# A change to a kernel

A Trainium2 kernel in raw Bass. Each change is traced through the code before it is run; then its result is given, and at the end why.

## The inputs

From the reference program:

~~~python
D_MODEL = 1024
BATCH = 1
SEQ = 256
DEPTH = 1
CTX_LEN = 256
GRID_W = 64
EPS = 1e-6
N_MOD = 6
GDN_HEADS = 8
GDN_HEAD_DIM = 128
GDN_WIDTH = GDN_HEADS * GDN_HEAD_DIM
GDN_CHUNK = 64
CONV_SIZE = 3
GLA_HEADS = 4
GLA_KEY_DIM = D_MODEL // 2
GLA_VALUE_DIM = D_MODEL
GLA_DK = GLA_KEY_DIM // GLA_HEADS
GLA_DV = GLA_VALUE_DIM // GLA_HEADS
GLA_GATE_RANK = 16
GLA_GATE_NORMALIZER = 16.0
GLA_CHUNK = 64
N_EXPERTS = 32
TOP_K = 4
D_EXPERT = D_MODEL
SWIGLU_LIMIT = 7.0
SWIGLU_ALPHA = 1.702
MOE_BLOCK = 128
IN_SPLITS = (GDN_WIDTH, GDN_WIDTH, GDN_WIDTH, GDN_WIDTH, 2 * GDN_HEADS, 2 * GDN_HEADS,
             GLA_KEY_DIM, GLA_KEY_DIM, GLA_VALUE_DIM, GLA_VALUE_DIM, 2 * GLA_GATE_RANK, 2 * D_MODEL)
D_IN = 4 * GDN_WIDTH + 4 * GDN_HEADS + 2 * GLA_KEY_DIM + 2 * GLA_VALUE_DIM + 2 * GLA_GATE_RANK + 2 * D_MODEL
F32 = jnp.float32
_first_inputs = first_inputs
_narrow_inputs = first_inputs
DEPTH_2 = 2
N_META = 16
A_HEAD_DIM = 64
A_W = D_MODEL // 2
IDX_HEADS = 8
def setup_inputs(seed=0):
    out = dict(first_inputs(seed))
    for name, value in second_inputs(seed + 1).items():
        if name != "x":
            out[name + "_2"] = value
    return out
def setup_inputs(seed=0):
    import zlib
    import numpy as np
    out = dict(_drawn_inputs(seed))
    spreads = {}
    factors = {'diff_lambda_2': 4.054}
    for name, (base, spread) in spreads.items():
        noise = np.random.default_rng([zlib.crc32(name.encode()), seed]).standard_normal(out[name].shape)
        drawn = base * np.exp(spread * noise) if base else spread * noise
        out[name] = jnp.asarray(drawn.astype(out[name].dtype))
    for name, factor in factors.items():
        out[name] = (out[name] * factor).astype(out[name].dtype)
    return out
~~~

## The kernel

This version passes the check below. Parts that the changes do not touch are left out, as marked.

~~~python
import contextlib
import math
import concourse.bass as bass
import numpy as np
from concourse import mybir
from concourse.alu_op_type import AluOpType as ALU
F32 = mybir.dt.float32
FR = mybir.dt.float32r
U32 = mybir.dt.uint32
ACT = mybir.ActivationFunctionType
AX = mybir.AxisListType
P = 128
D = 1024
KT = D // P
CTX, LAT = 256, 256
TOK = CTX + LAT
EPS = 1e-6
C = 64
NT = TOK // P
GDN_H, GLA_H = 8, 4
LEVELS = 7
# ... lines 22 to 38 left out
K_ID, K_ONE, K_BLK = 0, 128, 256
# ... lines 40 to 48 left out
K_N = K_QUAD + Q
HP = P // 2
# ... lines 51 to 84 left out
        for lv in range(LEVELS - 1):
# ... lines 86 to 93 left out
    cs = np.stack([np.tile(np.cos(ang), (4, 1)), np.tile(np.sin(ang), (4, 1))], 1).astype(np.float32)
# ... lines 95 to 123 left out
def stage(nc, names, held=()):
    with contextlib.ExitStack() as ctx:
        sems = [ctx.enter_context(nc.semaphore(n)) for n in names.split()]
# ... lines 127 to 131 left out
            def _(dve):
                for s in every[0::4]:
                    dve.sem_clear(s)
            @block.scalar
            def _(act):
                for s in every[1::4]:
                    act.sem_clear(s)
            @block.tensor
            def _(pe):
                for s in every[2::4]:
                    pe.sem_clear(s)
            @block.sync
            def _(sp):
                for s in every[3::4]:
                    sp.sem_clear(s)
# ... lines 147 to 149 left out
        def _(dve):
            for s in sems[0::4]:
                dve.sem_clear(s)
        @block.scalar
        def _(act):
            for s in sems[1::4]:
                act.sem_clear(s)
        @block.tensor
        def _(pe):
            for s in sems[2::4]:
                pe.sem_clear(s)
        @block.sync
        def _(sp):
            for s in sems[3::4]:
                sp.sem_clear(s)
def rsqrt_stage(nc, tag, ps, src, tiles, n, width, ones, sq, rinv, mean_of, eps=EPS):
    with stage(nc, f"{tag}_sq {tag}_sum {tag}_var {tag}_std {tag}_inv") as (block, squared, summed, var, std, inv):
        @block.vector
        def _(dve):
            for k in range(tiles):
                dve.tensor_tensor(sq[:, k, :n], src(k), src(k), ALU.mult).then_inc(squared, 1)
            dve.wait_ge(summed, 1)
            dve.tensor_scalar(rinv, ps[:, :n], 1.0 / mean_of, eps, ALU.mult, ALU.add).then_inc(var, 1)
            dve.wait_ge(std, 1)
            dve.reciprocal(rinv, rinv).then_inc(inv, 1)
        @block.tensor
        def _(pe):
            for k in range(tiles):
                pe.wait_ge(squared, k + 1)
                ins = pe.matmul(ps[:, :n], ones, sq[:, k, :n], start=(k == 0), stop=(k == tiles - 1))
            ins.then_inc(summed, 1)
        @block.scalar
        def _(act):
            act.wait_ge(var, 1)
            act.activation(rinv, rinv, ACT.Sqrt).then_inc(std, 1)
def both_types(ctx, nc, name, shape):
    with nc.sbuf_tensor(name, shape, F32) as plain:
        pass
    return plain, ctx.enter_context(nc.sbuf_tensor(f"{name}_r", shape, FR))
class Split:
    def __init__(self, raw, lo, hi, xs):
        self.raw, self.lo, self.hi, self.xs = raw, lo, hi, xs
    @classmethod
    def alloc(cls, ctx, nc, name, n):
        raw, lo = both_types(ctx, nc, f"{name}_raw", [P, KT, 8 * P])
        hi = ctx.enter_context(nc.sbuf_tensor(f"{name}_hi", [P, RING_HI, 8 * P], FR))
        xs = ctx.enter_context(nc.sbuf_tensor(f"{name}_xs", [P, RING_HI, 2, n], FR))
        return cls(raw, lo, [hi[:, i, :] for i in range(RING_HI)], xs)
def split_project(nc, tag, ps, buf, wview, blocks, tiles, rhs, n, evac):
    cols = tiles * P
    raw, lo, hi, xs = buf.raw, buf.lo, buf.hi, buf.xs
    loads = " ".join(f"{tag}_load{k}" for k in range(KT))
    with stage(nc, f"{tag}_used {tag}_mm {tag}_out {tag}_hi {tag}_lo {loads}") as (block, used, done, taken, his, los, *loaded):
        @block.sync
        def _(sp):
            with sp.Fori(0, blocks) as b:
                for k in range(KT):
                    sp.wait_ge(used, b * KT + (k + 1))
                    sp.dma_start(raw[:, k, :cols], wview(b, k)).then_inc(loaded[k], 16)
        @block.scalar
        def _(act):
            with act.Fori(0, blocks) as b:
                for k in range(KT):
                    act.wait_ge(loaded[k], b * 16 + 16)
                    act.wait_ge(used, b * KT + (k + 1 + KT - RING_HI))
                    act.activation(xs[:, k % RING_HI, 0, :n], rhs(b, k), ACT.Copy).then_inc(his, 1)
                    act.activation(hi[k % RING_HI][:, :cols], raw[:, k, :cols], ACT.Copy).then_inc(his, 1)
        @block.tensor
        def _(pe):
            pe.sem_inc(used, KT)
            with pe.Fori(0, blocks) as b:
                for k in range(KT):
                    pe.wait_ge(los, b * 2 * KT + 2 * (k + 1))
                    x_hi, x_lo = xs[:, k % RING_HI, 0, :n], xs[:, k % RING_HI, 1, :n]
                    for m in range(tiles):
                        w_hi = hi[k % RING_HI][:, m * P:(m + 1) * P]
                        w_lo = lo[:, k, m * P:(m + 1) * P]
                        if k == 0:
                            pe.wait_ge(taken, b * tiles + (m + 1))
                        pe.matmul(ps[m][:, :n], w_hi, x_hi, start=(k == 0), stop=False)
                        pe.matmul(ps[m][:, :n], w_hi, x_lo, start=False, stop=False)
                        ins = pe.matmul(ps[m][:, :n], w_lo, x_hi, start=False, stop=(k == KT - 1))
                        if k == KT - 1:
                            ins.then_inc(done, 1)
                    if k < KT - 1:
                        ins.then_inc(used, 1)
                pe.wait_ge(done, b * tiles + tiles)
                pe.sem_inc(used, 1)
        @block.vector
        def _(dve):
            def rest(b, k):
                dve.wait_ge(his, b * 2 * KT + 2 * (k + 1))
                dve.tensor_tensor(xs[:, k % RING_HI, 1, :n], rhs(b, k), xs[:, k % RING_HI, 0, :n].bitcast(F32),
                                  ALU.subtract).then_inc(los, 1)
                dve.tensor_tensor(lo[:, k, :cols], raw[:, k, :cols], hi[k % RING_HI][:, :cols].bitcast(F32),
                                  ALU.subtract).then_inc(los, 1)
            def take(b):
                for m in range(tiles):
                    dve.wait_ge(done, b * tiles + (m + 1))
                    evac(dve, ps[m], m, b).then_inc(taken, 1)
            dve.sem_inc(taken, tiles)
            for k in range(AHEAD):
                rest(0, k)
            if blocks > 1:
                with dve.Fori(0, blocks - 1) as b:
                    for k in range(AHEAD, KT):
                        rest(b, k)
                    for k in range(AHEAD):
                        rest(b + 1, k)
                    take(b)
            for k in range(AHEAD, KT):
                rest(blocks - 1, k)
            take(blocks - 1)
RING_HI = 4
# ... lines 264 to 266 left out
def build(nc, a, out):
    with contextlib.ExitStack() as ctx:
        def sb(name, shape, c=ctx, dt=F32):
            return c.enter_context(nc.sbuf_tensor(name, shape, dt))
        ps = Banks(ctx.enter_context(nc.psum_tensor("banks", [P, 8, 512], F32)))
        con = sb("con", [P, K_N])
        vec = sb("vec", [P, 8 * P])
        xT = sb("xT", [P, KT, LAT])
        modT = sb("modT", [P, 48, 2])
        metaT = sb("metaT", [P, KT, META])
        cs = sb("cs", [P, KT, 2])
        rows_stored = ctx.enter_context(nc.semaphore("bias_rows_stored"))
        wba_in = ctx.enter_context(nc.semaphore("wba_in"))
        lr_in = ctx.enter_context(nc.semaphore("lr_in"))
        head0_in = ctx.enter_context(nc.semaphore("gla_w0"))
        ident, ones = con[:, K_ID:K_ID + P], con[:, K_ONE:K_ONE + P]
        ring = ctx.enter_context(contextlib.ExitStack())
        with contextlib.ExitStack() as mix:
            hT, hT_lo = both_types(mix, nc, "hT", [P, KT, TOK])
            wba = sb("wba", [P, KT, 32], mix)
            wg = sb("wg", [3 * 16, GLA_H * P], mix)
            with nc.sbuf_tensor("lrT", [3 * 16, TOK], F32) as lrT:
                pass
            spare = sb("mg_spare", [P, TOK], mix, FR)
            yaT = sb("yaT", [P, GDN_H, LAT], mix)
            with contextlib.ExitStack() as early:
                first = First(early, nc, hT_lo)
# ... lines 294 to 300 stand in the diff
        ring.close()
        second(nc, a, ps, con, vec, xT, metaT, rows_stored, ident, ones, out)
class First:
    def __init__(self, ctx, nc, hT_lo):
        def sb(name, shape, dt=F32):
            return ctx.enter_context(nc.sbuf_tensor(name, shape, dt))
        self.gcon = sb("gcon", [P, G_N])
        self.rowc = sb("rowc", [P, 2, 2 * GDN_H])
        with nc.sbuf_tensor("hot2", [32, 2 * T2], F32) as self.hot, nc.sbuf_tensor("rel2", [32, 12], F32) as self.rel:
            pass
        self.XT = sb("XT", [P, 2, 3 * P])
        with nc.sbuf_tensor("meta_tok", [META, D], F32) as self.meta:
            pass
        self.X = sb("X", [P, 2, NT, P])
        with nc.sbuf_tensor("tokens", [P, NT, D], F32) as self.tokens:
            pass
        self.hT_hi, self.hT_lo = sb("hT_hi", [P, KT, TOK], FR), hT_lo
        with nc.sbuf_tensor("lw0", [P, KT, 6 * P], F32) as self.head0:
            pass
        self.w_raw, self.w_lo = both_types(ctx, nc, "gdn_w", [P, 4, KT, P])
        self.w_hi = sb("gdn_w_hi", [P, W_HI, KT, P], FR)
        self.w_ready = ctx.enter_context(nc.semaphore("ba_w"))
        self.hot_in = ctx.enter_context(nc.semaphore("ba_hot"))
        self.loaded = [ctx.enter_context(nc.semaphore(f"gdn_w{n}")) for n in range(4)]
# ... lines 325 to 327 left out
W_HI = 3
def prepare(nc, a, ps, con, vec, xT, modT, cs, hT, wba, wba_in, first, ident, ones):
    with contextlib.ExitStack() as ctx:
        def sb(name, shape):
            return ctx.enter_context(nc.sbuf_tensor(name, shape, F32))
# ... lines 333 to 335 left out
        sq = hT
# ... lines 337 to 362 left out
        mod_in = [ctx.enter_context(nc.semaphore(f"mod_in{k}")) for k in range(KT)]
        def quarter(g):
            return slice(g * Q, (g + 1) * Q)
# ... lines 366 to 371 left out
            def _(sp):
                sp.dma_start(con[:, :], a["k_con"]).then_inc(con_in, 16)
                sp.dma_start(tokens[:, 0:2, :], a["ctx"].rearrange("a (t p) d -> p (a t) d", p=P)).then_inc(tok_in, 16)
                sp.dma_start(tokens[:, 2:4, :], a["x"].rearrange("a (t p) d -> p (a t) d", p=P)).then_inc(tok_in, 16)
                for k in range(KT):
                    sp.dma_start(ring[:, k, :], a["w_mod"][0][k * P:(k + 1) * P, 0:4 * 512]).then_inc(mod_in[k], 16)
                sp.dma_start(wba[:, :, :], a["w_in"][0, :, COL_BETA:COL_BETA + 32].rearrange("(k p) n -> p k n", p=P)).then_inc(wba_in, 16)
                for n in range(4):
                    first.load(sp, a, 0, n)
                for d, (al, dt) in enumerate((("a_log_f", "dt_bias_f"), ("a_log_b", "dt_bias_b"))):
                    for n, x in enumerate((al, dt)):
                        sp.dma_start(first.rowc[:, n, d * GDN_H:(d + 1) * GDN_H], a[x].broadcast_to([P, GDN_H])).then_inc(first.w_ready, 16)
                sp.dma_start(first.gcon[:, :], a["k_gdn"]).then_inc(first.w_ready, 16)
                sp.dma_start(first.hot[:, :], a["k_hot"]).then_inc(first.hot_in, 16)
                sp.dma_start(first.rel[:, :], a["rel_bias_2"]).then_inc(first.hot_in, 16)
                sp.dma_start(first.meta[:, :], a["meta_2"]).then_inc(first.hot_in, 16)
            @block.gpsimd
            def _(pool):
                pool.memset(pairs[:, :, :], 0.0).then_inc(latent, 1)
                pool.wait_ge(tok_v, KT)
                pool.tensor_copy(xT[:, :, :], allT[:, :, CTX:TOK]).then_inc(latent, 1)
# ... lines 393 to 488 left out
def gdn(nc, a, ps, con, vec, hT, yaT, metaT, wba, wba_in, wg, lrT, lr_in, head0_in, first, rows_stored, ident, ones):
    w_in = a["w_in"]
    H = GDN_H
    with contextlib.ExitStack() as ctx:
        def sb(name, shape):
            return ctx.enter_context(nc.sbuf_tensor(name, shape, F32))
        def sems(names):
            return [ctx.enter_context(nc.semaphore(f"gdn_{n}")) for n in names.split()]
# ... lines 497 to 516 left out
        qT = sb("qT", [P, LAT])
# ... lines 518 to 532 left out
        gcon, hot, rel, meta, rowc, loaded, XT, X = first.gcon, first.hot, first.rel, first.meta, first.rowc, first.loaded, first.XT, first.X
        w_raw, w_lo, w_hi, hT_hi, hT_lo = first.w_raw, first.w_lo, first.w_hi, first.hT_hi, first.hT_lo
# ... lines 535 to 557 left out
        def rows_of(g):
            return slice(g * HP, (g + 1) * HP)
        TILES = [(t, g, b) for t in range(2) for g, b in ((0, 0), (1, 1), (0, 1), (1, 0))]
        eye = gcon[:, G_EYE:G_EYE + HP].unsqueeze(1).broadcast_to([P, NT, HP])
        (k_mm, v_mm, q_mm, z_mm, k_tr, q_tr, v_tr, kT_mm, qT_mm, gram_mm, qk_mm, m_tr, x_mm, up_mm, w_mm, u_mm,
         ws_mm, su_mm, o_mm, f_tr) = sems(
            "k_mm v_mm q_mm z_mm k_tr q_tr v_tr kT_mm qT_mm gram_mm qk_mm m_tr x_mm up_mm w_mm u_mm ws_mm su_mm o_mm f_tr")
        (k_in, v_in, q_in, z_in, silu_k, silu_v, silu_q, silu_z, dec_ex, attd_ex, eg_ex, x_sb, w_sb, squared, std,
         v_sb, kT_sb, qT_sb, o_sb) = sems(
            "k_in v_in q_in z_in silu_k silu_v silu_q silu_z dec_ex attd_ex eg_ex x_sb w_sb squared std v_sb kT_sb qT_sb o_sb")
        (conv, m_v, tt_v, var_v, rin_v, k_v, q_v, on_v, vn_v, s_v, att_v, qg_v, y_v) = sems(
# ... lines 569 to 575 stand in the diff
        part = kT
        def quarter(g):
            return slice(g * Q, (g + 1) * Q)
        NL = LEVELS - 1
        K_AT = ((0, 1), (2, 3), (4,), (5,), (6,), (7,))
        def w_round(act, h, n):
            u = 4 * h + n
            act.wait_ge(loaded[n], 16 * (h + 1))
            if u >= W_HI:
                act.wait_ge((k_mm, v_mm, q_mm, z_mm)[(u - W_HI) % 4], (u - W_HI) // 4 + 1)
            act.activation(w_hi[:, u % W_HI, :, :], w_raw[:, n, :, :], ACT.Copy).then_inc(w_hi_a, 1)
        def w_rest(dve, h, n):
            u = 4 * h + n
            dve.wait_ge(w_hi_a, u + 1)
            dve.tensor_tensor(w_lo[:, n, :, :], w_raw[:, n, :, :], w_hi[:, u % W_HI, :, :], ALU.subtract).then_inc(w_lo_v, 1)
        def project(pe, h, n, out, lo, ks):
            u = 4 * h + n
            for k in ks:
# ... lines 594 to 597 left out
                hi = w_hi[:, u % W_HI, k, :]
# ... lines 599 to 678 left out
        with nc.Block(no_gpsimd_drain=True) as block:
# ... lines 680 to 814 left out
            def _(sp):
                gates_sp(sp)
                for h in range(2, H):
                    for n, used in enumerate((k_mm, v_mm, q_mm, z_mm)):
                        sp.wait_ge(used, h)
                        first.load(sp, a, h, n)
                    i = 2 * (h - 2)
                    sp.wait_ge(brow_v, 2)
                    sp.dma_start(a["bias_rows"][:, i:i + 2, :].rearrange("p h s -> h p s"),
                                 brow[i:i + 2, :].unsqueeze(1).broadcast_to([2, P, 2 * T2])).then_inc(rows_stored, 16)
                sp.wait_ge(z_mm, H)
                load_head0(sp, w_in, first.head0, head0_in)
                sp.wait_ge(rows_stored, 16 * (H - 2))
            @block.tensor
            def _(pe):
# ... lines 830 to 845 left out
                for s in range(-1, H + 1):
                    if s == 0:
                        pe.wait_ge(brow_v, 3)
                    if live(s):
# ... lines 850 to 858 left out
                        for lv in range(1, LEVELS):
# ... lines 860 to 891 left out
                            for d in range(2):
                                pe.wait_ge(x_sb, 2 * NL * s + 2 * (lv - 1) + d + 1)
                                if last:
                                    for t in range(NT):
                                        at0 = (t // 2 + 1) * P + d * HP
# ... lines 897 to 899 left out
                                else:
                                    for t, g, b in TILES:
                                        at0 = t * (P + HP) + HP + g * HP
# ... lines 903 to 906 left out
                    if live(s + 2) and not live(s):
                        pe.wait_ge(z_in, s + 2)
                        project(pe, s + 2, 0, ps[6][:, :], 0, range(KT)).then_inc(k_mm, 1)
                    if live(s):
                        for d in range(2):
                            pe.wait_ge(tt_v, 2 * LEVELS * s + 2 * NL + d + 1)
# ... lines 913 to 919 left out
                                ins = pe.matmul(ps[2 + d][:, t * P:(t + 1) * P], Tt[:, d, t, :], vb[:, d, t, :],
                                                start=(t == 0), stop=True, skip_group_check=True)
# ... lines 922 to 930 stand in the diff
                            pe.wait_ge(ready, s + 2)
                            if n == 2 and live(s) and live(s + 2):
                                pe.wait_ge(row_act, 2 * (s + 2) + 2)
                            for t in range(lo, NT):
                                ins = pe.transpose(ps[b][:, (t - lo) * P:(t - lo + 1) * P], acc[:, n, t * P:(t + 1) * P], ident)
# ... lines 936 to 938 left out
                    for i in range(KT):
                        if live(s + 2):
                            ins = project(pe, s + 2, 1, ps[6][:, :], 0, (i,))
                            if i == KT - 1:
                                ins.then_inc(v_mm, 1)
# ... lines 944 to 1085 left out
            def _(dve):
# ... lines 1087 to 1090 left out
                for s in range(-1, H + 1):
                    if live(s):
                        for lv in range(LEVELS):
# ... lines 1094 to 1106 left out
                            if lv == 0:
# ... lines 1108 to 1111 left out
                                for d in range(2):
                                    dve.tensor_tensor(att[:, d, :, :], tiled(ps[7][:, LAT:TOK], 2), attd[:, d, :, :],
# ... lines 1114 to 1116 left out
                                for d in range(2):
                                    dve.tensor_tensor(qg[:, d, :], qT[:, :], eg[:, d, :], ALU.mult).then_inc(qg_v, 1)
                            if live(s + 1):
# ... lines 1120 to 1129 stand in the diff
                    def new_rows(i):
                        if live(s):
                            for d in range(2):
# ... lines 1133 to 1242 left out
                        pool.tensor_tensor(kd[:, d, :, :], ktok[:, :, :], over(EREST, d, h), ALU.mult).then_inc(kd_p, 1)
        clear_all(nc, (k_mm, v_mm, q_mm, z_mm, k_tr, q_tr, v_tr, kT_mm, qT_mm, gram_mm, qk_mm, m_tr, x_mm, up_mm, w_mm, u_mm,
                       ws_mm, su_mm, o_mm, f_tr, k_in, v_in, q_in, z_in, silu_k, silu_v, silu_q, silu_z, dec_ex, attd_ex, eg_ex,
# ... lines 1246 to 1295 stand in the diff
                sp.dma_start(wh[h % 2][:, :, at0:at0 + width], w_in[0, :, h * width + col:(h + 1) * width + col]
                             .rearrange("(k p) n -> p k n", p=P)).then_inc(loaded[h % 2], 16)
        steps = [[(0, 0), (0, 1), (1, 0), (1, 1), (2, 0), (2, 1), (3, 0), (3, 1)],
                 [(1, 1), (1, 0), (0, 1), (0, 0), (3, 1), (3, 0), (2, 1), (2, 0)]]
# ... lines 1300 to 1330 stand in the diff
                                pe.wait_ge(silu_a, 2 * (h - 1) + d + 1)
# ... lines 1332 to 1365 stand in the diff
                        for t in range(NT):
                            ins = pe.transpose(ps[d][:, t * P:(t + 1) * P],
                                               e4[:, d, 2 * t:2 * t + 2, :].rearrange("p c i -> p (c i)"), ident)
                        ins.then_inc(tr_mm, 1)
                    for d in range(2):
                        for t in range(2):
                            ins = pe.matmul(ps[2 + d][:, t * P:(t + 1) * P],
                                            e2[:, d, 2 * t:2 * t + 2, :].rearrange("p c i -> p (c i)"),
                                            e1[:, d, 2 * t:2 * t + 2, :].rearrange("p c i -> p (c i)"), start=True, stop=True)
                        ins.then_inc(gram_mm, 1)
                def turned(h):
                    pe.wait_ge(n_v, h + 1)
                    for t in range(2):
                        for e in range(2):
                            ins = pe.transpose(ps[4][:, e * LAT + t * P:e * LAT + (t + 1) * P], otok[:, t, e * P:(e + 1) * P], ident)
# ... lines 1381 to 1397 left out
                for h in range(GLA_H):
                    for i in range(8):
                        for d in range(2):
                            t, half = steps[d][i]
# ... lines 1402 to 1411 left out
                        if i >= 4:
                            places = []
                            for d in range(2):
                                t, half = steps[d][i]
# ... lines 1416 to 1427 left out
                        if h + 1 < GLA_H:
                            project(h + 1, i)
                        elif i == 0:
                            late_sum()
                        elif i == 3:
# ... lines 1433 to 1435 left out
                    if h + 1 < GLA_H:
                        inside(h + 1)
                        project(h + 1, 8)
                turned(GLA_H - 1)
            @block.vector
# ... lines 1441 to 1449 stand in the diff
                        else:
                            dve.wait_ge(mod_v, n)
                            dve.scalar_tensor_tensor(mod_sum[:, g, :], w, scale, mod_sum[:, g, :], ALU.mult, ALU.add).then_inc(mod_v, 1)
                def decay(h, part):
                    if part == 0:
                        for d in range(2):
# ... lines 1456 to 1458 left out
                            c = V_GLAB + d * GLA_H + h
                            dve.tensor_scalar(z[:, d, :], ps[6 + d][:, :], vec[:, c:c + 1], None, ALU.add).then_inc(z_v, 1)
                    elif part == 1:
                        dve.wait_ge(z_v, 2 * h + 2)
                        dve.scalar_tensor_tensor(lns[:, :, :], z[:, :, :], -1.0, z[:, :, :], ALU.mult, ALU.min).then_inc(lns_v, 1)
# ... lines 1464 to 1537 left out
                def state(h, i):
                    for d in range(2):
                        t, half = steps[d][i]
# ... lines 1541 to 1556 left out
                def norm(h, part):
# ... lines 1558 to 1563 left out
                    elif part == 1:
                        dve.wait_ge(sq_a, h + 1)
                        dve.tensor_scalar(oinv[:, :], osum[:, :], 1.0 / DV, EPS, ALU.mult, ALU.add).then_inc(var_v, 1)
                    elif part == 2:
                        dve.wait_ge(std_a, h + 1)
                        dve.reciprocal(oinv[:, :], oinv[:, :]).then_inc(inv_v, 1)
                        dve.wait_ge(inv_v, h + 1)
                        dve.tensor_tensor(otok[:, :, :], otok[:, :, :], oinv[:, :].unsqueeze(2).broadcast_to([P, 2, DV]),
                                          ALU.mult).then_inc(n_v, 1)
                    else:
                        dve.wait_ge(turn_mm, h + 1)
                        dve.wait_ge(silu_a, 2 * h + 2)
                        for e in range(2):
# ... lines 1577 to 1582 stand in the diff
                dve.memset(keep[:, :].rearrange("p (c i) -> p c i", i=C)[:, :, 0:1], 0.0)
                for part in range(8):
                    decay(0, part)
                for h in range(GLA_H):
                    for i in range(8):
                        if i < 7:
                            state(h, i)
                        if h and i == 0:
                            norm(h - 1, 0)
                        if h and 1 <= i < 4:
# ... lines 1593 to 1603 stand in the diff
                                              vec[:, V_BMOD + 2 * KT:V_BMOD + 6 * KT].rearrange("p (n g m) -> p n g m", n=2, g=4), ALU.add)
                for part in range(4):
                    norm(GLA_H - 1, part)
            @block.scalar
            def _(act):
                def root(h):
                    act.wait_ge(o_v, 2 * h + 2)
                    for t in range(2):
                        ins = act.activation(sq[:, t, :], otok[:, t, :], ACT.Square, accum_out=osum[:, t:t + 1])
# ... lines 1613 to 1618 stand in the diff
                    act.wait_ge(lns_v, h + 1)
# ... lines 1620 to 1638 stand in the diff
        self.w_gu, self.w_down = a["w_gu"][0], a["w_down"][0]
        self.raw = [ctx.enter_context(nc.sbuf_tensor(f"moe_raw{u}", [P, 16 * P], F32, side="right")) for u in range(EARLY_UNITS)]
        self.wr = ctx.enter_context(nc.sbuf_tensor("wr", [P, KT, E_N], F32, side="right"))
        self.br = ctx.enter_context(nc.sbuf_tensor("br", [P, E_N], F32, side="right"))
        self.wr_in = ctx.enter_context(nc.semaphore("r_w"))
        self.loaded = [ctx.enter_context(nc.semaphore(f"unit_in{u}")) for u in range(UNITS)]
    def load(self, sp, n):
        ph, e, q = self.order[n]
        if ph == "d":
            sp.dma_start(self.raw[n % UNITS][:, :].rearrange("p (k n) -> p k n", k=2),
                         self.w_down[e, q * 2 * P:(q + 1) * 2 * P, :].rearrange("(k p) n -> p k n", p=P)).then_inc(self.loaded[n % UNITS], 16)
        else:
            sp.dma_start(self.raw[n % UNITS][:, :], self.w_gu[e, q * P:(q + 1) * P, :]).then_inc(self.loaded[n % UNITS], 16)
def merge(nc, a, ps, hT, yaT, ybT, xT, modT, spare, units):
    W, RING, HIS = 4 * P, 12, 8
# ... lines 1654 to 1659 left out
    with contextlib.ExitStack() as ctx:
        def sb(name, shape, dt=F32):
            return ctx.enter_context(nc.sbuf_tensor(name, shape, dt))
        raw, rest = zip(*(both_types(ctx, nc, f"mg_raw{u}", [P, W]) for u in range(RING)))
        hi = [sb(f"mg_hi{u}", [P, W], FR) for u in range(HIS - 1)] + [spare]
# ... lines 1665 to 1678 left out
            def _(sp):
                for n, (ph, h, k) in enumerate(U):
                    if n >= RING:
                        sp.wait_ge(used, n - RING + 1)
                    w = {"gate": a["w_in"][0][:, COL_GATE:], "outa": a["w_out_a"][0], "outb": a["w_out_b"][0], "outm": a["w_out"][0]}[ph]
                    sp.dma_start(raw[n % RING][:, :], w[k * P:(k + 1) * P, h * W:(h + 1) * W]).then_inc(loaded[n % RING], 16)
                sp.dma_start(units.wr[:, :, :], a["w_router"][0].rearrange("(k p) n -> p k n", p=P)).then_inc(units.wr_in, 16)
                sp.dma_start(units.br[:, :], a["b_router"].broadcast_to([P, E_N])).then_inc(units.wr_in, 16)
                for n in range(EARLY_UNITS):
                    units.load(sp, n)
# ... lines 1689 to 1811 left out
UNITS, OVER_UNITS, LATE_UNITS, EARLY_UNITS = 18, 12, 3, 6
# ... lines 1813 to 1823 left out
def experts(nc, a, ps, con, vec, xT, modT, ident, ones, units):
    RMAX = LAT // SLOTS
    NJ = RMAX * E_N
    order, raw, loaded = units.order, units.raw, units.loaded
    place = {unit: n for n, unit in enumerate(order)}
    w_gu, w_down = a["w_gu"][0], a["w_down"][0]
    with contextlib.ExitStack() as ctx:
        def sb(name, shape, dt=F32):
            return ctx.enter_context(nc.sbuf_tensor(name, shape, dt))
# ... lines 1833 to 1838 left out
        with contextlib.ExitStack() as early:
            def tmp(name, shape, dt=F32):
                return early.enter_context(nc.sbuf_tensor(name, shape, dt))
# ... lines 1842 to 1911 left out
        with stage(nc, names, held=[*loaded, wr_in]) as (block, hot, gath, x_out, used, gu_out, turned, t_free, glu, clip,
                                               sig, act_ready, slots, s_out, y_out, bd_in,
                                               r_squared, norm_sum, r_var, r_std, h_ready, l_sum, l_sb, logits, h_tok, exps, ranks, h_act,
                                               gate_t, on_dve, scat, o_hot, o_gath, o_x_out,
                                               o_used, o_gu_out, o_turned, o_t_free, o_glu, o_sig, o_act_ready,
                                               o_gcol, o_gt_mm, o_gt_out, o_y_out, o_sc_mm, o_added, o_act_v, o_squared, o_summed, o_var, o_settled, out_act,
# ... lines 1918 to 2262 left out
            def _(sp):
                sp.dma_start(bd, a["b_down"][0]).then_inc(bd_in, 16)
                for n in range(EARLY_UNITS, UNITS - LATE_UNITS):
                    units.load(sp, n)
                sp.wait_ge(on_dve, marks["end"])
                for n in range(UNITS - LATE_UNITS, UNITS):
                    units.load(sp, n)
                for n in range(UNITS, len(order)):
                    sp.wait_ge(used, n - UNITS + 1)
                    units.load(sp, n)
                some = flag_of(sp)
                sp.wait_ge(res, KT)
                further_sp(sp, some)
# ... lines 2276 to 2432 left out
    first = l < DEPTH2 - 1
# ... lines 2434 to 2437 left out
    t, br, _, ms = group
# ... lines 2439 to 2449 left out
    rest = [(2, s) for s in range(8, IX_STEPS)]
# ... lines 2451 to 2488 left out
    part = table([(l, i, h) for l in range(DEPTH2) for i, g in enumerate(GR[l]) for h in range(len(passes(g)))])
# ... lines 2490 to 2516 left out
        def sb(name, shape, dt=F32, c=ctx):
            return c.enter_context(nc.sbuf_tensor(name, shape, dt))
        hT = sb("h2", [P, KT, T2])
        big = sb("big2", [P, 4 * KT, T2])
        cat = sb("cat", [P, KT, T2])
        cs = sb("cs2", [P, 2, T2])
# ... lines 2523 to 2527 left out
        raw, rest = zip(*(both_types(ctx, nc, f"w2_raw{u}", [P, UNIT2]) for u in range(RING2)))
        hi = [sb(f"w2_hi{u}", [P, UNIT2], FR) for u in range(HI2)]
# ... lines 2530 to 2533 left out
        at0 = sb("ret_at0", [META, 4, T2])
# ... lines 2535 to 2562 left out
        sq, fin = big[:, 0:KT, 0:LAT], big[:, KT:2 * KT, 0:LAT]
# ... lines 2564 to 3526 left out
~~~

## The check

Each version is built for the chip and then run in the instruction-level simulator with its race detector on. The run must end, and the outputs must be finite and agree with the reference within bounds. A version can fail by a data race, a semaphore race, a deadlock, NaN or inf, wrong values, a read of memory that it has not written, or a refusal by the build. The simulator fills memory that was never written with NaN and refuses most reads of bytes that still belong to an earlier tile.

## Change 1, to the kernel above

~~~diff
--- before.py
+++ after.py
@@ -294,7 +294,7 @@
                 prepare(nc, a, ps, con, vec, xT, modT, cs, hT, wba, wba_in, first, ident, ones)
                 gdn(nc, a, ps, con, vec, hT, yaT, metaT, wba, wba_in, wg, lrT, lr_in, head0_in, first, rows_stored, ident, ones)
             ybT = sb("ybT", [P, KT, LAT], mix)
-            gla(nc, a, ps, con, vec, hT, ybT, modT, cs, wg, lrT, lr_in, first.head0, head0_in, ident, ones)
+            gla(nc, a, ps, con, vec, hT, ybT, modT, cs, wg, lrT, lr_in, first, head0_in, ident, ones)
             units = Units(ring, nc, a)
             merge(nc, a, ps, hT, yaT, ybT, xT, modT, spare, units)
         experts(nc, a, ps, con, vec, xT, modT, ident, ones, units)
@@ -569,7 +569,7 @@
             "conv m_v tt_v var_v rin_v k_v q_v on_v vn_v s_v att_v qg_v y_v")
         (dec_p, attd_p, inc_p, eye_p, vb_p, kbg_p, kd_p, diag_a) = sems("dec_p attd_p inc_p eye_p vb_p kbg_p kd_p diag_a")
         w_hi_a, w_lo_v, h_hi_a, h_lo_v = sems("w_hi_a w_lo_v h_hi_a h_lo_v")
-        h_back, lr_sum, lr_sb, lr_mm = sems("h_back lr_sum lr_sb lr_mm")
+        lr_sum, lr_sb, lr_mm = sems("lr_sum lr_sb lr_mm")
         c = Count(None, conv)
         def live(h):
             return 0 <= h < H
@@ -922,9 +922,10 @@
                             ins.then_inc(u_mm, 1)
                     if s == H - 1:
                         pe.wait_ge(lr_in, 48)
-                        pe.wait_ge(h_back, KT)
                         for k in range(KT):
-                            ins = pe.matmul(ps[4][quarter(k % 4), :], wba[:, k, :], hT[:, k, :], start=(k < 4), stop=(k >= 4))
+                            pe.matmul(ps[4][quarter(k % 4), :], wba[:, k, :], hT_hi[:, k, :].bitcast(F32), start=(k < 4), stop=False)
+                        for k in range(KT):
+                            ins = pe.matmul(ps[4][quarter(k % 4), :], wba[:, k, :], hT[:, k, :], start=False, stop=(k >= 4))
                         ins.then_inc(lr_sum, 1)
                     if live(s + 1):
                         for n, b, tr, ready, lo in ((0, 4, k_tr, silu_k, 0), (2, 7, q_tr, silu_q, 2), (1, 5, v_tr, silu_v, 0)):
@@ -1120,10 +1121,6 @@
                                 taps(dve, c, s + 1, shares[lv], shares[lv + 1])
                             if lv == NL and live(s + 2):
                                 w_rest(dve, s + 2, 1)
-                            if s == H - 1:
-                                dve.wait_ge(z_mm, H)
-                                for k in ((lv,) if lv < LEVELS - 1 else range(lv, KT)):
-                                    dve.tensor_tensor(hT[:, k, :], hT_lo[:, k, :], hT_hi[:, k, :], ALU.add).then_inc(h_back, 1)
                     elif s < 0:
                         for n in range(1, 3):
                             w_rest(dve, 1, n)
@@ -1246,50 +1243,53 @@
                        x_sb, w_sb, squared, std, v_sb, kT_sb, qT_sb, o_sb, conv, m_v, tt_v, var_v, rin_v, k_v, q_v, on_v,
                        vn_v, s_v, att_v, qg_v, y_v, dec_p, attd_p, inc_p, eye_p, vb_p, kbg_p, kd_p, diag_a, *loaded, w_hi_a, w_lo_v, h_hi_a, h_lo_v,
                        ba_sum, ba_sb, mm, on_act, on_dve, zeroed, rows, row_act, bias_mm, brow_v, w_ready, hot_in,
-                       h_back, lr_sum, lr_sb, lr_mm))
+                       lr_sum, lr_sb, lr_mm))
 CONV_OPS = 3 * 9 + 2 * 3
 def load_head0(sp, w_in, w, head0_in):
     for at0, width, col in ((0, P, COL_GQ), (P, P, COL_GK), (2 * P, 2 * P, COL_GV), (4 * P, 2 * P, COL_RB)):
         sp.dma_start(w[:, :, at0:at0 + width], w_in[0, :, col:col + width].rearrange("(k p) n -> p k n", p=P)).then_inc(head0_in, 16)
-def gla(nc, a, ps, con, vec, hT, ybT, modT, cs, wg, lrT, lr_in, head0, head0_in, ident, ones):
+def gla(nc, a, ps, con, vec, hT, ybT, modT, cs, wg, lrT, lr_in, first, head0_in, ident, ones):
     w_in = a["w_in"]
     NC = TOK // C
     LC = CTX // C
     DV = 2 * P
     with contextlib.ExitStack() as ctx:
-        def sb(name, shape):
-            return ctx.enter_context(nc.sbuf_tensor(name, shape, F32))
+        def sb(name, shape, dt=F32):
+            return ctx.enter_context(nc.sbuf_tensor(name, shape, dt))
+        qT = sb("lqT", [P, LAT])
+        tot = sb("ltot", [P, NC])
+        gl = sb("lgl", [P, 2, 2, NC])
+        sb("lpad", [P, 480 - LAT - 5 * NC])
+        sb("hT_hi_held", [P, KT, TOK], FR)
+        w0_lo = sb("lw0_lo", [P, KT, 6 * P], FR)
+        w1_raw, w1_lo = both_types(ctx, nc, "wh1", [P, KT, 6 * P])
+        wh, wh_lo = [first.head0, w1_raw], [w0_lo, w1_lo]
+        hT_hi, hT_lo = first.hT_hi, first.hT_lo
+        w_hi = sb("lw_hi", [P, 2, KT, 2 * P], FR)
         z = sb("lz", [P, 2, TOK])
         lns = sb("lns", [P, 2, TOK])
         cum = sb("cum", [P, 2, NC, C])
         keep = sb("keep", [P, TOK])
         kT = sb("lkT", [P, TOK])
-        qT = sb("lqT", [P, LAT])
-        tot = sb("ltot", [P, NC])
-        gl = sb("lgl", [P, 2, 2, NC])
-        sb("lpad", [P, 224 - 5 * NC])
-        sb("lw0_held", [P, KT, 6 * P])
-        wh = [head0, sb("wh1", [P, KT, 6 * P])]
+        e1, e2 = (z[:, d, :].rearrange("p (d c i) -> p d c i", d=2, i=C) for d in range(2))
+        e4 = lns[:, :, :].rearrange("p d (c i) -> p d c i", i=C)
         v = sb("lv", [P, 2, NT, DV])
         rb = sb("rb", [P, 2, 2, LAT])
-        e1 = sb("le1", [P, 2, LC, C])
-        e2 = sb("le2", [P, 2, LC, C])
         e3 = sb("le3", [P, 2, 2, LC, C])
-        e4 = sb("le4", [P, 2, NC, C])
         kd = sb("lkd", [P, 2, NT, P])
         att = sb("latt", [P, 2, 2, P])
         S = sb("lS", [P, 2, DV])
         otok = sb("lotok", [P, 2, DV])
-        sq = sb("lsq", [P, 2, DV])
+        sq = ps[5][:, :].rearrange("p (t n) -> p t n", t=2)
         osum = sb("losum", [P, 2])
         oinv = sb("loinv", [P, 2])
         loaded = [head0_in, ctx.enter_context(nc.semaphore("gla_w1"))]
-        mod_ring = sb("mod_ring", [P, 3, KT // 2, 512])
+        mod_ring = sb("mod_ring", [P, 3, 2, 512])
         mod_sum = sb("mod_sum", [P, 8, 512])
         mod_in = [ctx.enter_context(nc.semaphore(f"mod_late{p}")) for p in range(3)]
         def load_mod(sp, u):
-            g, half = 4 + u // 2, u % 2
-            sp.dma_start(mod_ring[:, u % 3], a["w_mod"][0][half * 4 * P:(half + 1) * 4 * P, g * 512:(g + 1) * 512]
+            g, part = 4 + u // 4, u % 4
+            sp.dma_start(mod_ring[:, u % 3], a["w_mod"][0][part * 2 * P:(part + 1) * 2 * P, g * 512:(g + 1) * 512]
                          .rearrange("(k p) n -> p k n", p=P)).then_inc(mod_in[u % 3], 16)
         def load_head(sp, h):
             for at0, width, col in ((0, P, COL_GQ), (P, P, COL_GK), (2 * P, DV, COL_GV), (4 * P, DV, COL_RB)):
@@ -1300,31 +1300,46 @@
         with stage(nc, "gla_gate_mm gla_q_mm gla_k_mm gla_v_mm gla_rb_mm gla_gram_mm gla_tr_mm gla_up0 gla_up1 gla_o_mm gla_turn_mm "
                        "gla_z_v gla_lns_v gla_zm_v gla_q_v gla_one_v gla_k_v gla_dz_v gla_z16_v gla_scan_v gla_tot_v gla_rev_v "
                        "gla_cum_v gla_vv gla_diff_v gla_e_v gla_kd_v gla_att_v gla_s0 gla_s1 gla_o_v gla_sq_a gla_var_v gla_inv_v "
-                       "gla_n_v gla_y_v gla_exp_a gla_ln_a gla_ex_a gla_silu_a gla_std_a gla_mod_v gla_mod_mm gla_mod_sb gla_kept", held=loaded + mod_in + [lr_in]) as \
+                       "gla_n_v gla_y_v gla_exp_a gla_ln_a gla_ex_a gla_silu_a gla_std_a gla_mod_v gla_mod_mm gla_mod_sb gla_kept gla_hi_a gla_lo_v gla_lo_p", held=loaded + mod_in + [lr_in]) as \
                 (block, gate_mm, q_mm, k_mm, v_mm, rb_mm, gram_mm, tr_mm, up0, up1, o_mm, turn_mm,
                  z_v, lns_v, zm_v, q_v, one_v, k_v, dz_v, z16_v, scan_v, tot_v, rev_v,
                  cum_v, v_v, diff_v, e_v, kd_v, att_v, s0, s1, o_v, sq_a, var_v, inv_v,
-                 n_v, y_v, exp_a, ln_a, ex_a, silu_a, std_a, mod_v, mod_mm, mod_sb, kept):
+                 n_v, y_v, exp_a, ln_a, ex_a, silu_a, std_a, mod_v, mod_mm, mod_sb, kept, hi_a, lo_v, lo_p):
             ups, ss = (up0, up1), (s0, s1)
             @block.sync
             def _(sp):
                 def late(*units):
                     for u in units:
-                        sp.wait_ge(mod_v, KT // 2 * (u - 2))
+                        sp.wait_ge(mod_v, 2 * (u - 2))
                         load_mod(sp, u)
                 for u in range(3):
                     load_mod(sp, u)
                 load_head(sp, 1)
-                late(3, 4, 5)
+                late(*range(3, 11))
                 for h in range(GLA_H - 2):
                     sp.wait_ge(rb_mm, 2 * h + 2)
                     load_head(sp, h + 2)
-                    late(*range(6 + 4 * h, 10 + 4 * h))
-                late(14, 15)
+                    late(*range(11 + 8 * h, 19 + 8 * h))
+                late(*range(27, 32))
             @block.tensor
             def _(pe):
+                def split_in(u, k):
+                    if k % 4 == 0:
+                        pe.wait_ge(hi_a, 2 * u + k // 4 + 1)
+                        if u == 0:
+                            pe.wait_ge(lo_v, k // 4 + 1)
+                        else:
+                            pe.wait_ge(lo_p, 2 * (u - 1) + k // 4 + 1)
+                def columns(out, h, j, at0, lo):
+                    u = 3 * h + j
+                    for k in range(KT):
+                        split_in(u, k)
+                        hi, rest = w_hi[:, u % 2, k, at0:at0 + P], wh_lo[h % 2][:, k, j * DV + at0:j * DV + at0 + P]
+                        pe.matmul(out, hi, hT_hi[:, k, lo:], start=(k == 0), stop=False)
+                        pe.matmul(out, hi, hT_lo[:, k, lo:], start=False, stop=False)
+                        ins = pe.matmul(out, rest, hT_hi[:, k, lo:], start=False, stop=(k == KT - 1))
+                    return ins
                 def project(h, part):
-                    w = wh[h % 2]
                     if part == 0:
                         for d in range(2):
                             if h:
@@ -1332,34 +1347,30 @@
                             pe.matmul(ps[6 + d][:, :], wg[32 * d:32 * d + 16, h * P:(h + 1) * P], lrT[32 * d:32 * d + 16, :],
                                       start=True, stop=True).then_inc(gate_mm, 1)
                     elif part == 1:
-                        pe.wait_ge(loaded[h % 2], 64 * (h // 2 + 1))
                         pe.wait_ge(z_v, 2 * h + 1)
-                        for k in range(KT):
-                            ins = pe.matmul(ps[6][:, 0:LAT], w[:, k, 0:P], hT[:, k, CTX:], start=(k == 0), stop=(k == KT - 1))
-                        ins.then_inc(q_mm, 1)
+                        columns(ps[6][:, 0:LAT], h, 0, 0, CTX).then_inc(q_mm, 1)
                     elif part == 2:
                         pe.wait_ge(z_v, 2 * h + 2)
-                        for k in range(KT):
-                            ins = pe.matmul(ps[7][:, :], w[:, k, P:2 * P], hT[:, k, :], start=(k == 0), stop=(k == KT - 1))
-                        ins.then_inc(k_mm, 1)
+                        columns(ps[7][:, :], h, 0, P, 0).then_inc(k_mm, 1)
                     elif part < 7:
                         t = part - 3
                         if t == 0:
                             pe.wait_ge(q_v, h + 1)
                         if t == 2:
                             pe.wait_ge(k_v, h + 1)
+                        u, out = 3 * h + 1, ps[6 + t // 2][:, t % 2 * DV:(t % 2 + 1) * DV]
                         for k in range(KT):
-                            ins = pe.matmul(ps[6 + t // 2][:, t % 2 * DV:(t % 2 + 1) * DV], hT[:, k, t * P:(t + 1) * P],
-                                            w[:, k, 2 * P:4 * P], start=(k == 0), stop=(k == KT - 1))
+                            split_in(u, k)
+                            hi, rest = w_hi[:, u % 2, k, :], wh_lo[h % 2][:, k, DV:2 * DV]
+                            pe.matmul(out, hT_hi[:, k, t * P:(t + 1) * P], hi, start=(k == 0), stop=False)
+                            pe.matmul(out, hT_hi[:, k, t * P:(t + 1) * P], rest, start=False, stop=False)
+                            ins = pe.matmul(out, hT_lo[:, k, t * P:(t + 1) * P], hi, start=False, stop=(k == KT - 1))
                         if t % 2:
                             ins.then_inc(v_mm, 1)
                     else:
                         e = part - 7
                         pe.wait_ge(v_v, 2 * h + e + 1)
-                        for k in range(KT):
-                            ins = pe.matmul(ps[6 + e][:, 0:LAT], w[:, k, (4 + e) * P:(5 + e) * P], hT[:, k, CTX:],
-                                            start=(k == 0), stop=(k == KT - 1))
-                        ins.then_inc(rb_mm, 1)
+                        columns(ps[6 + e][:, 0:LAT], h, 2, e * P, CTX).then_inc(rb_mm, 1)
                 def inside(h):
                     for d in range(2):
                         pe.wait_ge(e_v, 8 * h + 4 * d + 3)
@@ -1441,9 +1452,9 @@
             def _(dve):
                 def late_mod(g):
                     for k in range(KT):
-                        n, u = KT * g + k, 2 * g + k // 4
-                        w, scale = mod_ring[:, u % 3, k % 4, :], cs[:, k, 0:1]
-                        if k % 4 == 0:
+                        n, u = KT * g + k, 4 * g + k // 2
+                        w, scale = mod_ring[:, u % 3, k % 2, :], cs[:, k, 0:1]
+                        if k % 2 == 0:
                             dve.wait_ge(mod_in[u % 3], u // 3 * 16 + 16)
                         if k == 0:
                             dve.tensor_scalar(mod_sum[:, g, :], w, scale, None, ALU.mult).then_inc(mod_v, 1)
@@ -1577,6 +1588,10 @@
                             ins = dve.scalar_tensor_tensor(ybT[:, 2 * h + e, :], ps[4][:, e * LAT:(e + 1) * LAT],
                                                            vec[:, V_GLAN + e:V_GLAN + e + 1], rb[:, h % 2, e, :], ALU.mult, ALU.mult)
                         ins.then_inc(y_v, 1)
+                for f in range(2):
+                    dve.wait_ge(hi_a, f + 1)
+                    dve.tensor_tensor(w0_lo[:, 4 * f:4 * f + 4, 0:DV], wh[0][:, 4 * f:4 * f + 4, 0:DV],
+                                      w_hi[:, 0, 4 * f:4 * f + 4, :].bitcast(F32), ALU.subtract).then_inc(lo_v, 1)
                 dve.memset(att[:, :, :, :], 0.0)
                 dve.memset(keep[:, :], 1.0).then_inc(kept, 1)
                 dve.wait_ge(kept, 1)
@@ -1593,11 +1608,15 @@
                             norm(h - 1, i)
                         if h + 1 < GLA_H:
                             decay(h + 1, i)
-                        elif i == 1:
+                        if h + 1 == GLA_H:
+                            if i == 0:
+                                dve.wait_ge(rb_mm, 2 * GLA_H)
+                            dve.tensor_tensor(hT[:, i, CTX:], hT_lo[:, i, CTX:].bitcast(F32), hT_hi[:, i, CTX:].bitcast(F32), ALU.add)
+                        if h + 1 == GLA_H and i == 1:
                             dve.wait_ge(mod_mm, 1)
                             for n in range(2):
                                 dve.tensor_copy(mod_ring[:, 0, n, :], ps[6 + n][:, :]).then_inc(mod_sb, 1)
-                        elif i == 4:
+                        if h + 1 == GLA_H and i == 4:
                             dve.wait_ge(mod_mm, 2)
                             dve.tensor_tensor(modT[:, 2 * KT:6 * KT, 0].rearrange("p (n g m) -> p n g m", n=2, g=4),
                                               ps[6][:, 0:32].rearrange("p (n m g) -> p n g m", n=2, m=4),
@@ -1613,6 +1632,22 @@
                     ins.then_inc(sq_a, 1)
                     act.wait_ge(var_v, h + 1)
                     act.activation(oinv[:, :], oinv[:, :], ACT.Sqrt).then_inc(std_a, 1)
+                def round_up(u):
+                    h, j = u // 3, u % 3
+                    if j == 0:
+                        act.wait_ge(loaded[h % 2], 64 * (h // 2 + 1))
+                        if h:
+                            act.wait_ge(v_mm, 2 * h)
+                    elif j == 1:
+                        if h:
+                            act.wait_ge(rb_mm, 2 * h)
+                    else:
+                        act.wait_ge(k_mm, h + 1)
+                    for f in range(2):
+                        act.activation(w_hi[:, u % 2, 4 * f:4 * f + 4, :], wh[h % 2][:, 4 * f:4 * f + 4, j * DV:(j + 1) * DV],
+                                       ACT.Copy).then_inc(hi_a, 1)
+                round_up(0)
+                round_up(1)
                 for h in range(GLA_H):
                     if h >= 2:
                         root(h - 2)
@@ -1620,19 +1655,32 @@
                     act.activation(lns[:, :, :], lns[:, :, :], ACT.Exp).then_inc(exp_a, 1)
                     act.wait_ge(one_v, h + 1)
                     act.activation(lns[:, :, :], lns[:, :, :], ACT.Ln).then_inc(ln_a, 1)
+                    round_up(3 * h + 2)
                     for d in range(2):
                         act.wait_ge(diff_v, 8 * h + 4 * d + 4)
                         for x in (e1, e2, e4):
                             act.activation(x[:, d, :, :], x[:, d, :, :], ACT.Exp).then_inc(ex_a, 1)
                         act.activation(e3[:, h % 2, d, :, :], cum[:, d, LC:, :], ACT.Exp).then_inc(ex_a, 1)
                         act.activation(gl[:, h % 2, d, :], gl[:, h % 2, d, :], ACT.Exp).then_inc(ex_a, 1)
+                    if h + 1 < GLA_H:
+                        round_up(3 * h + 3)
                     for e in range(2):
                         act.wait_ge(rb_mm, 2 * h + e + 1)
                         if h >= 2:
                             act.wait_ge(y_v, h - 1)
                         act.activation(rb[:, h % 2, e, :], ps[6 + e][:, 0:LAT], ACT.Silu).then_inc(silu_a, 1)
+                    if h + 1 < GLA_H:
+                        round_up(3 * h + 4)
                 for h in range(GLA_H - 2, GLA_H):
                     root(h)
+            @block.gpsimd
+            def _(pool):
+                for u in range(1, 3 * GLA_H):
+                    for f in range(2):
+                        ks, cols = slice(4 * f, 4 * f + 4), slice(u % 3 * DV, (u % 3 + 1) * DV)
+                        pool.wait_ge(hi_a, 2 * u + f + 1)
+                        pool.tensor_tensor(wh_lo[u // 3 % 2][:, ks, cols], wh[u // 3 % 2][:, ks, cols],
+                                           w_hi[:, u % 2, ks, :].bitcast(F32), ALU.subtract).then_inc(lo_p, 1)
 class Units:
     def __init__(self, ctx, nc, a):
         self.order = stream_order()
~~~

### Trace

1. The diff, in order.
 - The `gla` call passes `first`. `h_back` is dropped.
 - The `lr_sum` product into `ps[4]` uses `hT_hi` plus `hT` (low part). The DVE `h_back` additions go.
 - `gla` allocations are reordered. `w0_lo`, `w1_lo`, `w_hi` are added, `e1`/`e2` alias `z`, `e4` aliases `lns`, `sq` is `ps[5]`, and `mod_ring` is halved.
 - `load_mod` and its schedule use 32 units. Semaphores `hi_a`, `lo_v`, `lo_p` are added.
 - PE `project` uses three products. DVE computes unit 0's remainder, ACT gets `round_up`, and a Pool block is added.
 - DVE restores `hT[:, i, CTX:]` during the last head.

2. Does `first.head0` still sit where `gla` reserves space? Before: ybT 8192, z 4096, lns 4096, cum 4096, keep 2048, kT 2048, qT 1024, tot 32, gl 128, pad 736, giving 26496 bytes. `First` puts rowc 128, XT 3072, X 4096 and `hT_hi` 16384 (23680) plus gcon before `lw0`, so gcon is 2816 and `hT_hi` starts at 10112. After: 8192 + 1024 + 32 + 128 + (480-256-40)*4 = 10112, then the held 16384, giving 26496. `hT_hi` is reserved exactly, and `lw0_lo` lies exactly on `head0`, an in-place pair like `both_types`.

3. Space. After 26496: two weights 49152, w_hi 16384, z/lns/cum/keep/kT 16384, v 8192, rb, e3, kd 12288, att/S/otok 6144, mod_ring 12288, mod_sum 16384, small ones. The total is about 163712, up 10240. Outer tensors without `con` are vec 4096, xT 8192, modT 384, metaT 512, cs 64, hT 16384, wba 1024, wg 2048, spare 2048, yaT 8192, or 42944. The sum is 206656 of about 208 KiB, leaving about 6,200 bytes, about 1,540 columns, for `con`. `K_N` is `K_QUAD + Q`, both set in omitted lines; the printed offsets (0, 128, 256, then up to `K_QUAD + Q`) show nothing near that.

4. The gdn product. Four quadrants of `ps[4]` get start at k<4 in the first loop; everything later adds. `wba` and the bitcast `hT_hi` are both F32. Hi plus lo, times `wba`, equals the old product. Does dropping `h_back` expose a read? Nothing writes `hT` or `hT_hi` after the split now. The PE has also passed `tt_v` of level `NL` for both directions of this head, and that follows the DVE work at earlier levels. `h_back` is gone from both the names and `clear_all`.

5. Head 0 across the block boundary. `load_head0` still waits `z_mm` >= H and fills w_raw plus two `w_hi` slots, not `hT_hi`. ACT waits `loaded[0]` 64 before its first read, and nobody writes that region earlier.

6. `w_hi` slot reuse, slot u%2. u=2 overwrites u=0 after `k_mm` 1; q and k of head 0 are done. u=3 overwrites u=1 after `v_mm` 2; u=4 overwrites u=2 after `rb_mm` 2. Last, u=11 overwrites u=9 after `k_mm` 4. Could Pool or DVE still read the old slot? PE waited `lo_p` (or `lo_v` for u=0) for both halves before those products, so their reads are ordered too.

7. Counts. `hi_a` is 2 per unit. u=0 waits 1 and 2 on DVE. Pool u=1 waits 3, 4 and brings `lo_p` to 2; PE asks `2*(u-1)+k//4+1`: 1, 2. For u=11 PE asks 21, 22, and Pool ends at 22. Each counter has one incrementing engine. The Pool operands are all SBUF, legal for GPSIMD.

8. Reloading `wh`. `load_head(h+2)` waits `rb_mm` 2h+2. Those products waited for the last remainder write, which waited for ACT's read of the raw bytes. Column ranges agree: j=0 covers q,k at 0..255, j=1 v at 256..511, j=2 rb at 512..767.

9. Can ACT block? h=0: units 0 and 1 first, then unit 2 after `k_mm` 1, which needs only `z_v` 2 and unit 0. Unit 3 waits `v_mm` 2, possible since unit 1 is ready. Silu waits `rb_mm`, with unit 2 ready; unit 4 follows. h=1: unit 6 needs `loaded[0]` 128, thus `rb_mm` 2 and `mod_v` 16. h=2: `root(0)` needs `var_v`, unit 9 needs `loaded[1]` 128 after `rb_mm` 4, and `v_mm` 6 arrives from loop 1. PE's part 0 for head 3 waits silu of head 2, which ACT issues before unit 10. No cycle appears.

10. Modulation ring. Unit u waits `2*(u-2)`, exactly the end of unit u-3. `g = 4+u//4` reaches 11; DVE uses `4*g+k//2` to 31. Units 3..10, 11..18, 19..26, 27..31 cover everything. Unit 10 needs `mod_v` 16, unit 18 needs 32, unit 26 needs 48: two groups per head. The calls of `late_mod` are omitted; the old batches of four units also make two groups per head. The final `mod_ring[:, 0, n, :]` uses n 0 and 1, which fit.

11. Aliased `e1`, `e2`, `e4`. Next head's `z` write comes at decay part 0. PE's gate product for head h+1 follows `inside(h)`, and the Trainium skill states matmuls complete in program order, so transposes and gram reads are finished once `gate_mm` is seen. The exact DVE wait is omitted. Within a head, `e2` for d=0 overwrites `z[:, 1]`; the reversed scan must be over by then. The omitted order of rev, cum and diff decides this; the semaphore list has them in that order.

12. `sq` in `ps[5]`: ACT writes F32, two 256-column halves, 2 KiB, one bank. Printed users are 2, 3, 4, 6, 7 and `ps[d]`. The omitted state and output products could use 5; no printed line does.

13. fp32r legality: both operands of every new product are FR (`w_hi`, `wh_lo`, `hT_hi`, `hT_lo`), each written by ACT, DVE or Pool under the FR name. The first product starts and only the last stops. Dropping lo*lo matches the gdn projection's precision.

14. Restoring `hT`. DVE waits `rb_mm` 8 at i=0, after every projection, then adds KT=8 slices in i=0..7. Does merge need the context columns? `yaT` and `ybT` hold only LAT columns, so only the restored part is indicated. The stage's end orders the writes before merge.

15. Weighing: the riskiest new access is Pool's in-place write over raw weights, closed by `pool.wait_ge(hi_a, 2 * u + f + 1)` before it and the PE's `lo_p` wait after it. Remaining doubts are the omitted users of bank 5, the decay order and `K_N`. No printed line fails, so the forecast is a pass.

Verdict before the run: it passes the check (chance of passing: 77 in 100).

### Result

The version read memory that it had not written, or went out of bounds.

~~~text
RuntimeError: Attempt to read data for sbuf tensor hT (id: 12) accessed memory that's potentially conflicting with
  - hT_r (line 188, 
~~~

## Trying a fix

The message, cut after `(line 188, `, refuses a read under the name `hT` (id 12) of bytes that `hT_r` owns; 188 belongs to `hT_r`. `both_types` lays the F32 `hT` and the FR `hT_r` on the same bytes, and `hT_lo` is `hT_r`. Before the change, DVE wrote `hT[:, k, :]` as low plus high part, and only then PE read `hT`. The change drops that write, yet its second `ps[4]` loop still reads `hT[:, k, :]`, while the bytes hold the low part written as `hT_lo`. A repair can read the low part through the owning name in F32. `hT_lo[:, k, :].bitcast(F32)` does that and keeps `h_back` away. The restoration in `gla` already reads `hT_lo` and writes `hT`, so it needs no such mending.

~~~diff
--- before.py
+++ after.py
@@ -926,5 +926,5 @@
                             pe.matmul(ps[4][quarter(k % 4), :], wba[:, k, :], hT_hi[:, k, :].bitcast(F32), start=(k < 4), stop=False)
                         for k in range(KT):
-                            ins = pe.matmul(ps[4][quarter(k % 4), :], wba[:, k, :], hT[:, k, :], start=False, stop=(k >= 4))
+                            ins = pe.matmul(ps[4][quarter(k % 4), :], wba[:, k, :], hT_lo[:, k, :].bitcast(F32), start=False, stop=(k >= 4))
                         ins.then_inc(lr_sum, 1)
                     if live(s + 1):
~~~

The address, operand type and sum stay the same, and the name is now the one that wrote the bytes, so this refusal should go. No semaphore count and no space total changes. The remaining risk is a second fault in `gla`, which this early stop hid: the aliases `e1`, `e2` and `e4` against left-out decay lines, bank 5, or a left-out reader of the context columns of `hT`. A pass is more likely than not. Chance of passing: 73 in 100.

The patched version passed the check.

The run confirms that the one changed read was the refused one, and that no further fault shows in this check; the patched version was not run on a chip. `hT_lo[:, k, :].bitcast(F32)` names the same bytes at the same width, so the program does the same as before and only the check falls quiet. Nothing of the change is given up. The write of the low part as `hT_lo` stands in lines left out; that it came last before the read follows from the message, the removed add and this pass. The printed lines show no other place to mend.

## Why change 1 failed

The check follows bytes by tensor and refuses most reads of bytes that still belong to another one. Before the change the DVE add, counted by `h_back`, gave them back to `hT` ahead of the read.

On a chip a tensor name does not exist; both names are one address, and the high part plus the low part is the intended sum. By the code, only the checker objects.

The trace in hindsight. Step 4 went wrong. It looked at this product and checked the sum, the PSUM start flags, the dtype of `wba` and `hT_hi`, and the order: "Nothing writes `hT` or `hT_hi` after the split now." That sentence was the finding, but it was taken as proof of no race. The step never asked which name had last written the bytes. The printed `both_types` lines, the removed DVE add and the stated refusal gave the answer. The neighbouring operand, `hT_hi[:, k, :].bitcast(F32)`, and the restore of step 14, whose line reads `hT_lo[:, i, CTX:].bitcast(F32)` before it writes `hT`, both show the proper form.

Step 4's sentence is also unqualified, although `gla` restores `hT[:, i, CTX:]` later. Step 13 says that both operands of every new product are FR; the diff adds one `lr_sum` product and alters the other, and both read F32 operands, so that sentence is false for the added one and the step did not look at the faulty read beside it. Step 15's "No printed line fails" is false for the same line.

To carry over. When a change removes the write that restored a buffer under one of two aliased names, look at every remaining read under that name and ask which name wrote its bytes last; in this checker equal addresses and dtype width do not suffice.
